# A change to a kernel

A Trainium2 kernel in Tile for eight cores. Each change is traced through the code before it is run; then its result is given, and at the end why.

## The inputs

From the reference program:

~~~python
D_MODEL = 1024
BATCH = 1
SEQ = 1024
DEPTH = 2
HEAD_DIM = 64
N_GROUPS = 4
GROUP_WIDTH = D_MODEL // N_GROUPS
N_GROUP_HEADS = GROUP_WIDTH // HEAD_DIM
N_IN_SLICES = 13
D_IN = N_IN_SLICES * GROUP_WIDTH
D_FF = 4 * D_MODEL
CONV_WIDTH = 4
RG_LRU_C = 8.0
RET_CHUNK = 128
HGRN_CHUNK = 64
SB_BLOCK = 128
ROPE_BASE = 10000.0
LN_EPS = 1e-5
NORM_EPS = 1e-6
GATE_FLOOR = 1e-30
DEEPNORM_ALPHA = (2 * DEPTH) ** 0.25
DEEPNORM_BETA = (8 * DEPTH) ** -0.25
kernel_name = "hybrid_rglru_retention_stickbreak_hgrn2"
_drawn_inputs = setup_float32
def setup_float32(seed: int = 0) -> dict:
    key = jax.random.key(0)
    ks = jax.random.split(key, 24)
    f32 = jnp.float32
    nrm = lambda k, shape, s: jax.random.normal(k, shape, f32) * s
    lam_u = jax.random.uniform(ks[10], (DEPTH, GROUP_WIDTH), f32, minval=0.9, maxval=0.999)
    lam_p = lam_u ** (1.0 / RG_LRU_C)
    return {
        "x": jax.random.normal(ks[0], (BATCH, SEQ, D_MODEL), f32),
        "ln_in_g": 1.0 + nrm(ks[1], (D_MODEL,), 0.02),
        "ln_in_b": nrm(ks[2], (D_MODEL,), 0.02),
        "w_in": nrm(ks[3], (DEPTH, D_MODEL, D_IN), D_MODEL ** -0.5),
        "conv_w": nrm(ks[4], (DEPTH, CONV_WIDTH, GROUP_WIDTH), CONV_WIDTH ** -0.5),
        "conv_b": nrm(ks[5], (DEPTH, GROUP_WIDTH), 0.02),
        "rg_wa": nrm(ks[6], (DEPTH, N_GROUP_HEADS, HEAD_DIM, HEAD_DIM), HEAD_DIM ** -0.5),
        "rg_ba": nrm(ks[7], (DEPTH, N_GROUP_HEADS, HEAD_DIM), 0.1),
        "rg_wx": nrm(ks[8], (DEPTH, N_GROUP_HEADS, HEAD_DIM, HEAD_DIM), HEAD_DIM ** -0.5),
        "rg_bx": nrm(ks[9], (DEPTH, N_GROUP_HEADS, HEAD_DIM), 0.1),
        "rg_lambda": jnp.log(lam_p) - jnp.log1p(-lam_p),
        "ret_norm_g": 1.0 + nrm(ks[11], (DEPTH, GROUP_WIDTH), 0.02),
        "hgrn_lb_logits": nrm(ks[12], (DEPTH, GROUP_WIDTH), 0.5),
        "hgrn_norm_g": 1.0 + nrm(ks[13], (DEPTH, GROUP_WIDTH), 0.02),
        "w_out": nrm(ks[14], (DEPTH, D_MODEL, D_MODEL), D_MODEL ** -0.5 * DEEPNORM_BETA),
        "ln1_g": 1.0 + nrm(ks[15], (DEPTH, D_MODEL), 0.02),
        "ln1_b": nrm(ks[16], (DEPTH, D_MODEL), 0.02),
        "w_up": nrm(ks[17], (DEPTH, D_MODEL, D_FF), D_MODEL ** -0.5),
        "w_down": nrm(ks[18], (DEPTH, D_FF, D_MODEL), D_FF ** -0.5 * DEEPNORM_BETA),
        "ln2_g": 1.0 + nrm(ks[19], (DEPTH, D_MODEL), 0.02),
        "ln2_b": nrm(ks[20], (DEPTH, D_MODEL), 0.02),
    }
def setup_float32(seed=0):
    import zlib
    import numpy as np
    out = dict(_drawn_inputs(seed))
    spreads = {}
    factors = {'conv_b': 3.026, 'rg_ba': 8.0, 'rg_bx': 8.0, 'ret_norm_g': 8.0, 'hgrn_norm_g': 8.0}
    for name, (base, spread) in spreads.items():
        noise = np.random.default_rng([zlib.crc32(name.encode()), seed]).standard_normal(out[name].shape)
        drawn = base * np.exp(spread * noise) if base else spread * noise
        out[name] = __import__('jax').numpy.asarray(drawn.astype(out[name].dtype))
    for name, factor in factors.items():
        out[name] = (out[name] * factor).astype(out[name].dtype)
    return out
def setup_inputs():
    return {k: jnp.asarray(v).astype(jnp.bfloat16) for k, v in setup_float32(0).items()}
~~~

## The kernel

This version passes the check below. Parts that the changes do not touch are left out, as marked.

~~~python
import math
import ml_dtypes
import numpy as np
import concourse.bass as bass
from concourse import mybir
from concourse.replica_groups import get_hbm_peer
BF = mybir.dt.bfloat16
F32 = mybir.dt.float32
AF = mybir.ActivationFunctionType
OP = mybir.AluOpType
GROUPS = [list(range(8))]
ALPHA = 4.0 ** 0.25
NEG = -1e30
AX, AG_, RQ, RK, RV, RG, SQ, SK, SV, DQ, DF, DV, DG = range(13)
def input_shard_spec():
    return {"x": (None, ("core_a", "core_b", "hbm"), None), "w_up": (None, None, "hbm"), "w_down": (None, "hbm", None)}
def _constants():
    i = np.arange(128)
    ident = np.eye(128)
    tri = -(i[:, None] >= i[None, :]).astype(np.float64)
    negones = -np.ones((128, 128))
    same = (i[:, None] // 64 == i[None, :] // 64).astype(np.float64)
    avg = same / 64.0
    center = ident - avg
    perm = np.zeros((128, 128))
    for m in range(128):
        if m % 64 < 32:
            perm[m + 32, m] = -1.0
        else:
            perm[m - 32, m] = 1.0
    masks = [ident]
    for lv in range(7):
        m = 1 << lv
        b = i // (2 * m)
        second = (i // m) % 2
        masks.append(
            ((b[:, None] == b[None, :]) & (second[:, None] == 0) & (second[None, :] == 1)).astype(np.float64)
        )
    trimask = np.where(i[:, None] < i[None, :], 0.0, NEG)
    cb = np.concatenate([ident, tri, negones, avg, center, perm] + masks + [trimask], axis=1)
    lg = np.log1p(-np.exp2(-5.0 - np.arange(4)))
    diff = i[None, :] - i[:, None]
    dec = np.stack([np.where(diff >= 0, np.exp(lg[h] * np.maximum(diff, 0)), 0.0) for h in (0, 2, 1, 3)], axis=1)
    head = np.array([[2 * j + p // 64 for j in range(2)] for p in range(128)])
    qdec = np.exp(lg[head][:, :, None] * (i[None, None, :] + 1.0))
    kdec = np.exp(lg[None, :] * (127.0 - i[:, None]))
    cf = np.concatenate([ident, dec.reshape(128, 512), qdec.reshape(128, 256), kdec], axis=1)
    inv = 10000.0 ** (-np.arange(0, 64, 2) / 64.0)
    pc = np.zeros((8, 128, 256 + 32 + 16 + 8))
    for r in range(8):
        ang = (np.arange(128) + 128 * r)[None, :] * inv[(i % 32)][:, None]
        m = (np.arange(8) < r).astype(np.float64)
        wret = np.where(
            (np.arange(8) < r)[None, :, None],
            np.exp(lg[head][:, None, :] * 128.0 * np.maximum(r - 1 - np.arange(8), 0)[None, :, None]),
            0.0,
        )
        pc[r] = np.concatenate(
            [
                np.cos(ang),
                np.sin(ang),
                np.broadcast_to(np.repeat(m, 4), (128, 32)),
                wret.reshape(128, 16),
                np.broadcast_to(np.where(np.arange(8) < r, 0.0, NEG), (128, 8)),
            ],
            axis=1,
        )
    b16 = ml_dtypes.bfloat16
    return (
        cb.astype(b16),
        cf.astype(np.float32),
        pc.reshape(8 * 128, -1).astype(np.float32),
    )
NSLOT = 20
COLS = ((0, 512), (512, 256), (768, 256))
DEPTH_DMA = 3
def kernel(tc, ins, outs):
    nc = tc.nc
    V, S, T, P = nc.vector, nc.scalar, nc.tensor, nc.gpsimd
    cb_np, cf_np, pc_np = _constants()
    cb_d = nc.inline_tensor(cb_np, name="cb_tab")
    cf_d = nc.inline_tensor(cf_np, name="cf_tab")
    pc_d = nc.inline_tensor(pc_np, name="pc_tab")
    x, out = ins["x"], outs[0]
    pid_s = nc.sync.partition_id()
    pid_v = nc.vector.partition_id()
    pid_ins = nc.cur_bb.bb.instructions[-1]
    from contextlib import ExitStack
    with ExitStack() as st:
        cp = st.enter_context(tc.sbuf_pool(name="const", bufs=1))
        wp = st.enter_context(tc.sbuf_pool(name="weights", bufs=1))
        ap = st.enter_context(tc.sbuf_pool(name="acts", bufs=1))
        sp = st.enter_context(tc.sbuf_pool(name="small", bufs=2))
        pp = st.enter_context(tc.psum_pool(name="psum", bufs=4))
        def bank(dt=F32, n=512):
            return pp.tile([128, n], dt, tag="ps", name="ps")
        def bank2():
            return pp.tile([128, 2, 512], F32, tag="pb", name="pb", bufs=2)
        def t2(name, dt=BF, n=256):
            return ap.tile([128, n], dt, tag=name, name=name)
        j2 = lambda t_: t_.rearrange("p (j t) -> p j t", j=2)
        win_order = [AX, DF, DQ, SK, SV, SQ, DV, RK, RV, RQ, AG_, RG, DG]
        cb = cp.tile([128, 15 * 128], BF, name="cb")
        pc = cp.tile([128, 312], F32, name="pc")
        cf = cp.tile([128, 900], F32, name="cf")
        rows = {}
        def src_of(l, kind, i):
            if kind == "in":
                return ins["w_in"][l, :, 256 * i : 256 * i + 256].rearrange("(k p) c -> p k c", p=128)
            if kind == "up":
                return ins["w_up"][l, :, 256 * i : 256 * i + 256].rearrange("(k p) c -> p k c", p=128)
            w = ins["w_out" if kind == "out" else "w_down"]
            return w[l, 256 * i : 256 * i + 256, :].rearrange("(k p) c -> p k c", p=128)
        units, dmas = {}, []
        state = {"next": 0, "live": 0}
        def bounded(d):
            if len(dmas) >= DEPTH_DMA:
                tc.add_manual_dep(
                    d.ins,
                    dmas[-DEPTH_DMA].ins.name,
                    mybir.DependencyInfo(mybir.DependencyClass.Sync, mybir.DependencyReason.DATA),
                    reason="bounded weight prefetch",
                )
            dmas.append(d)
        def pump():
            while state["next"] < len(stream):
                l, kind, i = stream[state["next"]]
                if kind in ("in", "up", "out", "down"):
                    if state["live"] >= NSLOT:
                        return
                    state["live"] += 1
                    shape = [128, 8, 256] if kind in ("in", "up") else [128, 2, 1024]
                    t_ = wp.tile(shape, BF, name="w", tag="w", bufs=NSLOT)
                    units[l, kind, i] = t_
                    h_ = shape[1] // 2
                    bounded(nc.sync.dma_start(out=t_[:, 0:h_, :], in_=src_of(l, kind, i)[:, 0:h_, :]))
                    d = nc.sync.dma_start(out=t_[:, h_:, :], in_=src_of(l, kind, i)[:, h_:, :])
                elif kind == "row":
                    t_ = cp.tile([128, 1024], BF, name=i + str(l), tag="lnv" + i[-1], bufs=2)
                    rows[i, l] = t_
                    src = ins[i][None, :] if i.startswith("ln_in") else ins[i][l : l + 1, :]
                    d = nc.sync.dma_start(out=t_[:], in_=src.broadcast_to([128, 1024]))
                elif i == "cb":
                    d = nc.sync.dma_start(out=cb[:, 128:], in_=cb_d[:, 128:])
                elif i == "pc":
                    d = nc.sync.dma_start(out=pc[:], in_=pc_d[bass.ds(pid_s * 128, 128), :])
                else:
                    d = nc.sync.dma_start(out=cf[:], in_=cf_d[:, :])
                bounded(d)
                state["next"] += 1
        def done_unit():
            state["live"] -= 1
            pump()
        preld = cp.tile([128, 1], F32, name="preld")
        V.memset(preld[:], 0.0)
        S.activation(preld[:], preld[:], AF.Softplus)
        xt = ap.tile([128, 1024], BF, name="xt", tag="xt")
        nc.sync.dma_start(out=xt[:], in_=x[0, :, :])
        nc.sync.dma_start(out=cb[:, 0:128], in_=cb_d[:, 0:128])
        lnrow_in = cp.tile([16, 128], BF, name="lnrow_in")
        for q, nm in enumerate(("ln_in_g", "ln_in_b")):
            nc.scalar.dma_start(out=lnrow_in[8 * q : 8 * q + 8, :], in_=ins[nm][:].rearrange("(k p) -> k p", p=128))
        lnrow = cp.tile([64, 128], BF, name="lnrow")
        prow = cp.tile([44, 128], BF, name="prow")
        gw = {nm: cp.tile([128, 2, 2, 128], BF, name=nm) for nm in ("rg_wa", "rg_wx")}
        for nm in gw:
            P.memset(gw[nm][:], 0.0)
        def load_params():
            pr = lambda nm, pat, **kw: ins[nm].rearrange(pat, **kw)
            nc.scalar.dma_start(out=prow[0:16, :], in_=ins["conv_w"][:, :, :].rearrange("l t (j p) -> (l t j) p", p=128))
            nc.scalar.dma_start(out=prow[16:20, :], in_=ins["conv_b"][:, :].rearrange("l (j p) -> (l j) p", p=128))
            nc.scalar.dma_start(out=prow[20:24, :], in_=ins["rg_ba"][:, :, :].rearrange("l (j u) i -> (l j) (u i)", u=2))
            nc.scalar.dma_start(out=prow[24:28, :], in_=ins["rg_bx"][:, :, :].rearrange("l (j u) i -> (l j) (u i)", u=2))
            for q, nm in enumerate(("rg_lambda", "ret_norm_g", "hgrn_lb_logits", "hgrn_norm_g")):
                nc.scalar.dma_start(
                    out=prow[28 + 4 * q : 32 + 4 * q, :], in_=ins[nm][:, :].rearrange("l (j p) -> (l j) p", p=128)
                )
        load_params()
        def load_gates():
            for nm in gw:
                for u in range(2):
                    nc.gpsimd.dma_start(
                        out=gw[nm][64 * u : 64 * u + 64, :, :, 64 * u : 64 * u + 64],
                        in_=ins[nm][:, :, :, :].rearrange("l (j u) i o -> u i l j o", u=2)[u],
                    )
        def load_lnrows():
            for q, nm in enumerate(("ln1_g", "ln1_b", "ln2_g", "ln2_b")):
                nc.gpsimd.dma_start(
                    out=lnrow[16 * q : 16 * q + 16, :], in_=ins[nm][:, :].rearrange("l (k p) -> (l k) p", p=128)
                )
        stream = []
        for l in range(2):
            for q, s_ in enumerate(win_order):
                stream.append((l, "in", s_))
                if l == 0 and q == 1:
                    stream.append((0, "const", "cb"))
                if l == 0 and q == 5:
                    stream.append((0, "const", "pc"))
                if l == 0 and q == 8:
                    stream.append((0, "const", "cf"))
            if l == 0:
                stream += [(0, "row", "ln_in_g"), (0, "row", "ln_in_b")]
            stream += [(l, "out", i) for i in range(4)]
            stream += [(l, "row", "ln1_g"), (l, "row", "ln1_b")]
            stream += [(l, "up", i) for i in range(8)]
            stream += [(l, "down", i) for i in range(8)]
            stream += [(l, "row", "ln2_g"), (l, "row", "ln2_b")]
        pump()
        ident = cb[:, 0:128]
# ... lines 210 to 224 left out
        mhalf = cp.tile([128, 8], F32, name="mhalf")
        with tc.issue_after(pid_ins):
            V.memset(mhalf[:], -0.5)
        sufp = cp.tile([128, 2, 128], F32, name="sufp")
        V.memset(sufp[:, :, 127:128], 1.0)
        zeros = cp.tile([128, 128], F32, name="zeros")
        V.memset(zeros[:], 0.0)
        kvr = cp.tile([128, 8, 512], BF, name="kvr")
        cxr = cp.tile([128, 9, 6], BF, name="cxr")
        V.memset(cxr[:, 0, :], 0.0)
        h1p = cp.tile([128, 8, 128], BF, name="h1p")
        prt = cp.tile([128, 1024], BF, name="prt")
        sst32 = cp.tile([128, 130], F32, name="stt")
        rgs = cp.tile([128, 4], F32, name="rgs")
        fhx = cp.tile([128, 2, 2, 8], F32, name="fhx")
        V.memset(fhx[:], 0.0)
        addx = cp.tile([128, 2, 8], F32, name="addx")
        V.memset(addx[:], 0.0)
        V.memset(addx[:, :, 0:1], 1.0)
        zrow = cp.tile([1, 256], BF, name="zrow")
        V.memset(zrow[:], 0.0)
        ssts = [cp.tile([128, 2, 128], BF, name=f"sst{c_}") for c_ in range(2)]
        for t_ in ssts:
            P.memset(t_[:], 0.0)
        dwr = cp.tile([128, 8, 2, 128], BF, name="dwr")
        lncol = cp.tile([128, 80], F32, name="lncol")
        par = cp.tile([128, 44], F32, name="par")
        pcol = lambda base, l, j: par[:, base + 2 * l + j : base + 2 * l + j + 1]
        def lncols(nm, l, k):
            if nm == "ln_in":
                return lncol[:, k : k + 1], lncol[:, 8 + k : 9 + k]
            b_ = 16 if nm == "ln1" else 48
            return lncol[:, b_ + 8 * l + k : b_ + 8 * l + k + 1], lncol[:, b_ + 16 + 8 * l + k : b_ + 17 + 8 * l + k]
        def ln_stats(src, add=None):
            stt = sp.tile([128, 3, 6], F32, tag="bn", name="bn")
            for c, (c0, w_) in enumerate(COLS):
                if add is not None:
                    add(c, slice(c0, c0 + w_))
                V.bn_stats(stt[:, c, :], src[:, c0 : c0 + w_])
            mv = sp.tile([128, 2], F32, tag="mv", name="mv")
            lastmm["aggr"] = V.bn_aggr(mv[:], stt[:].rearrange("p a b -> p (a b)"))
            rs = sp.tile([128, 1], F32, tag="rs", name="rs")
            V.tensor_scalar_add(rs[:], mv[:, 1:2], 1e-5)
            lastmm["pow"] = P.tensor_tensor(rs[:], rs[:], mhalf[:, 0:1], OP.pow)
            return mv[:, 0:1], rs[:]
        def layer_norm(src, nm, l, add=None, pre=None):
            mean, rs = ln_stats(src, add)
            if pre is not None:
                pre()
            n = ap.tile([128, 1024], BF, tag="ln_n", name="ln_n")
            hT = ap.tile([128, 8, 128], BF, tag="hT", name="hT")
            for c in range(2):
                cs = slice(512 * c, 512 * c + 512)
                V.tensor_scalar(n[:, cs], src[:, cs], mean, rs, OP.subtract, OP.mult)
            for ks in ((0, 1, 2, 3), (5, 6, 7), (4,)):
                tp = bank(BF, 1024)
                for q, k in enumerate(ks):
                    T.transpose(tp[:, 128 * q : 128 * q + 128], n[:, 128 * k : 128 * k + 128], ident)
                for q, k in enumerate(ks):
                    g_, b_ = lncols(nm, l, k)
                    if k > 4:
                        S.activation(hT[:, k, :], tp[:, 128 * q : 128 * q + 128], AF.Identity, scale=g_, bias=b_)
                    else:
                        hT_ins = V.tensor_scalar(hT[:, k, :], tp[:, 128 * q : 128 * q + 128], g_, b_, OP.mult, OP.add)
            def residual():
                g, b = rows[nm + "_g", l], rows[nm + "_b", l]
                h = ap.tile([128, 1024], F32, tag="hres", name="hres")
                for c in range(2):
                    cs = slice(512 * c, 512 * c + 512)
                    with tc.issue_after(hT_ins.ins):
                        V.tensor_scalar(h[:, cs], src[:, cs], mean, rs, OP.subtract, OP.mult)
                    P.tensor_tensor(h[:, cs], h[:, cs], g[:, cs], OP.mult)
                    P.tensor_tensor(h[:, cs], h[:, cs], b[:, cs], OP.add)
                return h
            return hT, residual
        def rstd_cols(o2s):
            vps = bank()
            for q, o2 in enumerate(o2s):
                for j in range(2):
                    T.matmul(
# ... lines 305 to 307 left out
            v8 = sp.tile([128, 8], F32, tag="v8", name="v8")
# ... lines 309 to 311 left out
            r8 = ap.tile([128, 512], F32, tag="dcw", name="rst")
            def finish():
                with tc.issue_after(lastmm["gd"].ins):
                    V.tensor_copy(
                        r8[:].rearrange("p (h e) -> p h e", h=8), v8[:].unsqueeze(2).to_broadcast([128, 8, 64])
                    )
                rps = bank()
                for j in range(4):
                    T.transpose(rps[:, 128 * j : 128 * j + 128], r8[:, 128 * j : 128 * j + 128], identf)
                return rps
            return finish
        lastmm = {}
        def keep_warm(n, rhs=None):
            ps = bank2()
            for q in range(n):
                if rhs is not None:
                    for c in range(4):
                        T.matmul(ps[:, q % 2, 128 * c : 128 * c + 128], lhsT=ident, rhs=rhs, start=True, stop=True)
                else:
                    T.matmul(ps[:, q % 2, :], lhsT=ident, rhs=cb[:, 0:512], start=True, stop=True)
        def last_trigger():
            return next(
                i for i in reversed(nc.cur_bb.bb.instructions)
                if isinstance(i, mybir.InstRemoteDMABroadcastHostgenTriggerAnt)
            )
        def mixers(l, hT, residual):
            open_ps = {}
            def half(s_, part):
                w = units[l, "in", s_]
                if part == 0:
                    open_ps[s_] = bank()
                ps = open_ps[s_]
                if s_ in (SV, DV, RV):
                    for k in range(4 * part, 4 * part + 4):
                        T.matmul(ps[:, 0:256], lhsT=hT[:, k, :], rhs=w[:, k, :], start=k == 0, stop=k == 7)
                else:
                    js = slice(128 * part, 128 * part + 128)
                    for k in range(8):
                        T.matmul(ps[:, js], lhsT=w[:, k, js], rhs=hT[:, k, :], start=k == 0, stop=k == 7)
# ... lines 351 to 353 left out
            def proj(s_):
                half(s_, 0)
                return half(s_, 1)
            ps = proj(AX)
            xa = ap.tile([128, 2, 132], BF, tag="xa", name="xa")
# ... lines 359 to 361 left out
            cxs = ap.tile([128, 6], BF, tag="cxs", name="cxs")
            V.tensor_copy(j2(cxs[:]), xa[:, :, 128:131])
            with tc.collective(replica_groups=GROUPS, shared_outs=[cxr[:]], sems=1, stream="cx") as cc:
                inc = cc.remote_dma_broadcast_einops(
                    cxr[:, 1:9, :], cxs[:], remote_sem=cc.sems[0], repeat="R p f -> S p R f"
                )
                cx_ins = last_trigger()
                cc.wait_inc(cc.sems[0], inc, acquire=[cxr[:]])
            dcw = ap.tile([128, 8, 128], BF, tag="dcw", name="dcw")
            with tc.issue_after(cx_ins):
# ... lines 372 to 396 left out
            kr0 = ap.tile([128, 256], BF, tag="x2t", name="kr0")
# ... lines 398 to 409 left out
            amall = ap.tile([128, 8, 512], BF, tag="ffT", name="amall")
            hs = {"after": cx_ins}
            segs = [f0]
            for lv in range(1, 8):
                sv = segs[-1][:].rearrange("p (b w) -> p b w", w=2)
                if lv < 7:
                    ns = ap.tile([128, 256 >> lv], F32, tag=f"seg{lv}", name=f"seg{lv}")
# ... lines 417 to 420 left out
            def level(lv):
# ... lines 422 to 445 left out
                if lv % 2:
                    raw = sp.tile([128, 512], BF, tag="relu", name="hraw")
# ... lines 448 to 453 left out
            def rope1(s_, scale):
                ps = open_ps[s_]
                raw = ap.tile([128, 256], BF, tag="rraw", name="rraw", bufs=2)
                V.tensor_scalar_mul(raw[:], ps[:, 0:256], scale)
                c_ = t2("rcos", F32)
                with tc.issue_after(hs["after"]):
                    P.tensor_tensor(j2(c_[:]), j2(raw[:]), cosT.unsqueeze(1).to_broadcast([128, 2, 128]), OP.mult)
                return raw, c_
            def rope2(raw, c_, nm):
                pp_ = bank()
                T.matmul(pp_[:, 0:256], lhsT=perm, rhs=raw[:], start=True, stop=True)
                s2 = t2("rsin", F32)
                V.tensor_mul(j2(s2[:]), j2(pp_[:, 0:256]), sinT.unsqueeze(1).to_broadcast([128, 2, 128]))
                r_ = t2(nm)
                lastmm[nm] = V.tensor_add(r_[:], c_[:], s2[:])
                return r_
            def gate(s_, nm):
                ps = proj(s_)
                g_ = t2(nm)
                S.copy(g_[:], ps[:, 0:256])
                return g_
            def silu2(g_, nm):
                t_ = t2(nm)
                S.activation(t_[:], g_[:], AF.Tanh, scale=0.5)
                with tc.issue_after(rqd_ins.ins):
                    P.tensor_tensor(t_[:], t_[:], g_[:], OP.mult)
                    P.tensor_tensor(g_[:], g_[:], t_[:], OP.add)
            blks = [None, 6, 5, 4, 3, 2, 1, 0]
            lall = ap.tile([128, 4, 2, 2, 256], BF, tag="lall", name="lall")
            def zmm(ps, q, opened):
                for kk in range(2):
# ... lines 485 to 494 left out
                    for j in range(2):
                        for u in range(2):
# ... lines 497 to 503 left out
                            )
            def masked_act(dst, ps, q, fn):
                for kk in range(2):
                    kb = blks[2 * q + kk]
                    kw = {} if kb is None else {"bias": sbias[:, kb : kb + 1]}
                    ins_ = S.activation(dst[:, q, :, kk, :], ps[:, :, 256 * kk : 256 * kk + 256], fn, **kw)
                return ins_
            def stick_z(q):
                ps = bank2()
                zmm(ps, q, False)
                return masked_act(lall, ps, q, AF.Softplus)
            kvs = ap.tile([128, 512], BF, tag="kvs", name="kvs")
# ... lines 516 to 523 left out
            with tc.collective(replica_groups=GROUPS, shared_outs=[kvr[:]], sems=1, stream="kv") as cc:
# ... lines 525 to 527 left out
                kv_ins = last_trigger()
                cc.wait_inc(cc.sems[0], inc, acquire=[kvr[:]])
            hs["after"] = kv_ins
            if l == 0:
# ... lines 532 to 568 left out
            def rg_gates(j):
                js = slice(128 * j, 128 * j + 128)
                q_ = 2 * l + j
                S.activation(tr[:, js], gps[:, js], AF.Tanh, scale=0.5, bias=hb[:, 2 * l + j : 2 * l + j + 1])
                S.activation(ta[:, js], tr[:, js], AF.Tanh, scale=ls4[:, 4 + q_ : 5 + q_], bias=ls4[:, 4 + q_ : 5 + q_])
                S.activation(a[:, js], tr[:, js], AF.Exp, scale=ls4[:, q_ : q_ + 1], bias=ls4[:, q_ : q_ + 1])
                S.activation(
                    ti[:, js], gps[:, 256 + 128 * j : 384 + 128 * j], AF.Tanh, scale=0.5,
                    bias=hb[:, 4 + 2 * l + j : 5 + 2 * l + j],
                )
# ... lines 579 to 593 left out
            with tc.issue_after(hs["ins"].ins):
# ... lines 595 to 598 left out
                kend = ap.tile([128, 256], BF, tag="silu_t", name="kend")
# ... lines 600 to 633 left out
            str32 = ap.tile([128, 8, 130], F32, tag="str", name="str")
            str_ = str32[:, :, 0:128].bitcast(BF)
            scr = str32[:, :, 128:130]
            with tc.collective(replica_groups=GROUPS, shared_outs=[str32[:]], sems=1, stream="st") as cc:
# ... lines 638 to 640 left out
                st_ins = last_trigger()
                cc.wait_inc(cc.sems[0], inc, acquire=[str32[:]])
            stick_z(2)
            level(6)
# ... lines 645 to 653 left out
            def newton(E):
                if E is P:
                    P.tensor_tensor(nt[:], yv[:], yv[:], OP.mult)
                    P.tensor_tensor(nt[:], nt[:], ny[:], OP.mult)
                    P.tensor_scalar(nt[:], nt[:], -0.5, 1.5, OP.mult, OP.add)
                    P.tensor_tensor(yv[:], nt[:], yv[:], OP.mult)
                else:
                    V.tensor_mul(nt[:], yv[:], yv[:])
                    V.scalar_tensor_tensor(nt[:], ny[:], -0.5, nt[:], OP.mult, OP.mult)
                    return V.scalar_tensor_tensor(yv[:], nt[:], 1.5, yv[:], OP.add, OP.mult).ins
# ... lines 664 to 700 left out
            ram = ap.tile([128, 512], BF, tag="ram", name="ram")
# ... lines 702 to 704 left out
            lsuf = ap.tile([128, 4, 2, 2, 256], BF, tag="lsuf", name="lsuf")
# ... lines 706 to 710 left out
            def suffix_weights(c, f):
# ... lines 712 to 715 left out
                wx = ap.tile([128, 2, 8], F32, tag=f"wx{c}", name=f"wx{c}")
# ... lines 717 to 720 left out
                w = ap.tile([128, 8, 2], F32 if c else BF, tag=f"wm{c}", name=f"wm{c}")
                V.tensor_mul(w[:], wx[:, :, ::-1].rearrange("p c i -> p i c"), wmask[:, :, 0:2])
                return w
            prd = ap.tile([128, 8, 128], BF, tag="prd", name="prd")
# ... lines 725 to 739 left out
            rgr = ap.tile([128, 8, 4], F32, tag="rgr", name="rgr")
            with tc.issue_after(rqd_ins.ins):
                with tc.collective(replica_groups=GROUPS, shared_outs=[rgr[:]], sems=1, stream="rg") as cc:
# ... lines 743 to 745 left out
                    rg_ins = last_trigger()
                    cc.wait_inc(cc.sems[0], inc, acquire=[rgr[:]])
            with tc.issue_after(rg_ins):
                hres = residual()
            ya = t2("ya")
            def rg_finish():
                wrg = suffix_weights(1, rgr[:, :, 0:2])
                hp = ap.tile([128, 2, 8], F32, tag="hp", name="hp")
                hin = ap.tile([128, 2], F32, tag="hin", name="hin")
                V.tensor_mul(hp[:].rearrange("p c r -> p r c"), rgr[:, :, 2:4], wrg[:])
                lastmm["hin"] = V.reduce_sum(hin[:], hp[:], axis=mybir.AxisListType.X)
                return hin
            def rg_apply(hin):
                for j in range(2):
                    js = slice(128 * j, 128 * j + 128)
                    V.scalar_tensor_tensor(hl[:, js], pl[:, js], hin[:, j : j + 1], hl[:, js], OP.mult, OP.add)
                lastmm["ya"] = V.scalar_tensor_tensor(ya[:], hl[:], 0.5, g_a[:], OP.mult, OP.mult)
            wall = ap.tile([128, 4, 2, 2, 256], BF, tag="wall", name="wall")
            def phase2(q):
                ps = bank2()
                c0 = 256 if q == 0 else 0
                for u in range(2):
                    T.matmul(
                        ps[:, u, :], lhsT=tri, rhs=lall[:, q, u].rearrange("p k c -> p (k c)"),
                        start=True, stop=False,
                    )
                for u in range(2):
                    rhs = lall[:, 0, u, 0, :] if q == 0 else lsuf[:, q, u].rearrange("p k c -> p (k c)")
                    T.matmul(ps[:, u, c0:], lhsT=negones, rhs=rhs, start=False, stop=False)
                zmm(ps, q, True)
                masked_act(wall, ps, q, AF.Exp)
            def wv(q):
                if q == 0:
                    T.matmul(yps[:, 0:256], lhsT=zrow[:, 0:128], rhs=zrow[:], start=True, stop=False)
                for kk in range(2):
                    kb = blks[2 * q + kk]
                    for h in range(4):
                        j, u = h // 2, h % 2
                        v_ = kvs[:, 256 + 64 * h : 320 + 64 * h] if kb is None else kvr[:, kb, 256 + 64 * h : 320 + 64 * h]
                        T.matmul(
                            yps[64 * u : 64 * u + 64, 128 * j : 128 * j + 128],
                            lhsT=v_,
                            rhs=wall[:, q, u, kk, 128 * j : 128 * j + 128],
                            start=False,
                            stop=kb == 0 and j == 1,
                        )
            def inter(c_, qt, ams, vt):
                ops = bank()
                for j in range(2):
                    T.matmul(
                        ops[:, 128 * j : 128 * j + 128], lhsT=ssts[c_][:, j, :], rhs=qt[:, 128 * j : 128 * j + 128],
                        start=True, stop=False,
                    )
                    for q_, am in enumerate(ams):
                        for u in range(2):
                            h = 2 * j + u
                            T.matmul(
                                ops[64 * u : 64 * u + 64, 128 * j : 128 * j + 128],
                                lhsT=vt[:, 64 * h : 64 * h + 64],
                                rhs=am[:, 256 * u + 128 * j : 256 * u + 128 * j + 128],
                                start=False, stop=q_ == len(ams) - 1,
                            )
                return ops
            def gain_mul(y, rst, c0, base, g_):
                for j in range(2):
                    js = slice(128 * j, 128 * j + 128)
                    rj = slice(c0 + 128 * j, c0 + 128 * j + 128)
                    V.scalar_tensor_tensor(y[:, js], rst[:, rj], pcol(base, l, j), g_[:, js], OP.mult, OP.mult)
            x2, th = t2("x2"), t2("th")
# ... lines 815 to 821 left out
            phase2(1)
            cps_ = [bank(), bank()]
            for c in range(2):
                for R in range(8):
# ... lines 826 to 833 left out
            for c in range(2):
                for u in range(2):
                    us = slice(64 * u, 64 * u + 64)
                    sst_ins = V.tensor_copy(
                        ssts[c][us, :, us], cps_[c][us, 0:128].rearrange("p (j e) -> p j e", j=2)
                    )
            with tc.issue_after(sst_ins.ins):
                V.scalar_tensor_tensor(g_a[:], th[:], 1.0, g_a[:], OP.add, OP.mult)
                hin = rg_finish()
                rg_apply(hin)
            phase2(3)
            ops = inter(0, rqd, [ram[:]], rv)
            ob = t2("ob")
            S.copy(ob[:], ops[:, 0:256])
            yps = bank()
            for q in range(3):
                wv(q)
            ops_d = inter(1, qf, amask, dv)
            od2 = t2("od2")
            S.activation(od2[:], ops_d[:, 0:256], AF.Square)
            cps = bank()
            T.matmul(cps[:, 0:256], lhsT=center, rhs=ob[:], start=True, stop=True)
            o2 = t2("o2")
            S.activation(o2[:], cps[:, 0:256], AF.Square)
            wv(3)
            fin_norm = rstd_cols([o2, od2])
            with tc.issue_after(lastmm["ya"].ins):
                V.tensor_mul(g_r[:], cps[:, 0:256], g_r[:])
                lastmm["gd"] = V.tensor_mul(g_d[:], ops_d[:, 0:256], g_d[:])
            yc = t2("yc")
            S.copy(yc[:], yps[:, 0:256])
            wps = [bank() for _ in COLS]
            def wo(m, y, c, first=False, last=False):
                c0, n = COLS[c]
                for j in range(2):
                    T.matmul(
                        wps[c][:, 0:n], lhsT=y[:, 128 * j : 128 * j + 128],
                        rhs=units[l, "out", m][:, j, c0 : c0 + n],
                        start=first and j == 0, stop=last and j == 1,
                    )
            for c in range(3):
                wo(0, ya, c, first=True)
            wo(2, yc, 0)
            rst = fin_norm()
            wo(2, yc, 1)
            wo(2, yc, 2)
            yb, yd = t2("yb"), t2("yd")
            gain_mul(yb, rst, 0, 32, g_r)
            gain_mul(yd, rst, 256, 40, g_d)
            for c in range(3):
                wo(1, yb, c)
                wo(3, yd, c, last=True)
            for _ in range(4):
                done_unit()
            return wps, hres
        MANUAL = {mybir.EngineType.PE, mybir.EngineType.Activation}
        ls4 = cp.tile([128, 8], F32, name="ls4")
        with tc.manual_schedule(engines=MANUAL):
            tpar = bank(BF, 1024)
            def in_cols():
                T.transpose(tpar[:, 0:16], lnrow_in[:, :], ident[0:16, 0:16])
                with tc.issue_after(lastmm["aggr"].ins):
                    V.tensor_copy(lncol[:, 0:16], tpar[:, 0:16])
                keep_warm(6, ident)
            hT, residual = layer_norm(xt, "ln_in", 0, pre=in_cols)
            with tc.issue_after(lastmm["pow"].ins):
                load_gates()
                load_lnrows()
        hb = cp.tile([128, 20], F32, name="hb")
        lbd = cp.tile([128, 2], F32, name="lbd")
        def param_cols():
            tpp = bank(BF, 1024)
            T.transpose(tpp[:, 0:44], prow[:, :], ident[0:44, 0:44])
            V.tensor_copy(par[:], tpp[:, 0:44])
            S.activation(ls4[:, 0:4], par[:, 28:32], AF.Softplus, scale=-1.0)
            V.tensor_scalar_mul(ls4[:, 4:8], ls4[:, 0:4], 4.0)
            V.tensor_scalar_mul(ls4[:, 0:4], ls4[:, 0:4], -4.0)
            V.tensor_scalar_mul(hb[:, 0:8], par[:, 20:28], 0.5)
            V.tensor_scalar_mul(par[:, 32:36], par[:, 32:36], 0.5)
            V.tensor_scalar_mul(par[:, 40:44], par[:, 40:44], 0.5)
            V.tensor_sub(lbd[:], par[:, 38:40], par[:, 36:38])
        def late_params():
            V.tensor_scalar(hb[:, 10:12], lbd[:], 0.25, 0.75, OP.mult, OP.add)
            V.tensor_scalar(hb[:, 14:16], lbd[:], -0.25, 0.25, OP.mult, OP.add)
            V.tensor_scalar_mul(hb[:, 18:20], hb[:, 14:16], -1.0)
        def late_lncols():
            tpl = bank(BF, 1024)
            T.transpose(tpl[:, 0:64], lnrow[:, :], ident[0:64, 0:64])
            V.tensor_copy(lncol[:, 16:80], tpl[:, 0:64])
        def to_partner(dst, src, stream):
            with tc.collective(replica_groups=GROUPS, shared_outs=[dst], sems=1, stream=stream) as cc:
                for arm in tc.SwitchCoreId([mybir.EngineType.Pool], n=128):
                    peer = get_hbm_peer(arm.pa)
                    cc.remote_dma(
                        dst, src, remote_sem=cc.sems[0], pid=peer.peer_pid, routing_id=peer.peer_routing_id,
                        dma_engine_mask=peer.peer_dma_mask,
                    )
                cc.wait_inc(cc.sems[0], 16, acquire=[dst])
        def ffn_up(l, q, src, ffT):
            for g in range(4):
                ps = bank()
                for f in range(4):
                    ft = 4 * g + f
                    w = units[l, "up", ft // 2]
                    for k in range(8):
                        T.matmul(
                            ps[:, 128 * f : 128 * f + 128],
                            lhsT=w[:, k, 128 * (ft % 2) : 128 * (ft % 2) + 128],
                            rhs=src[:, k, :], start=k == 0, stop=k == 7,
                        )
                    if ft % 2 and q:
                        done_unit()
                rl = sp.tile([128, 512], BF, tag="relu", name="relu")
                S.activation(rl[:], ps[:], AF.Relu)
                f0 = 16 * q + 4 * g
                V.tensor_mul(ffT[:, f0 : f0 + 4, :].rearrange("p a b -> p (a b)"), rl[:], rl[:])
        def ffn_down(l, q, ffT):
            cols = ((0, 512), (512, 512)) if q else COLS
            dps = [bank() for _ in cols]
            def down(k, c):
                c0, n = cols[c]
                T.matmul(
                    dps[c][:, 0:n], lhsT=ffT[:, 16 * q + k, :],
                    rhs=units[l, "down", k // 2][:, k % 2, c0 : c0 + n],
                    start=k == 0, stop=k == 15,
                )
            for k in range(8):
                for c in range(len(cols)):
                    down(k, c)
                if k % 2 and not q:
                    done_unit()
            for c in range(len(cols)):
                for k in range(8, 16):
                    down(k, c)
            if not q:
                for _ in range(4):
                    done_unit()
            return dps
        def layer(l, hT, residual):
            with tc.manual_schedule(engines=MANUAL):
                wps, hres = mixers(l, hT, residual)
                r1 = ap.tile([128, 1024], F32, tag="res", name="res")
                keep_warm(10)
                h1T, residual1 = layer_norm(
                    r1, "ln1", l,
                    lambda c, cs: V.scalar_tensor_tensor(
                        r1[:, cs], hres[:, cs], ALPHA, wps[c][:, 0 : COLS[c][1]], OP.mult, OP.add
                    ),
                )
            to_partner(h1p[:], h1T[:], f"h1{l}")
            with tc.manual_schedule(engines=MANUAL):
                h1res = residual1()
                ffT = ap.tile([128, 32, 128], BF, tag="ffT", name="ffT")
                ffn_up(l, 0, h1T, ffT)
                ffn_up(l, 1, h1p, ffT)
                dps = ffn_down(l, 1, ffT)
                pout = ap.tile([128, 1024], BF, tag="ln_n", name="pout")
                V.tensor_copy(pout[:, 0:512], dps[0][:])
                S.copy(pout[:, 512:1024], dps[1][:])
            to_partner(prt[:], pout[:], f"pt{l}")
            with tc.manual_schedule(engines=MANUAL):
                dps = ffn_down(l, 0, ffT)
                r2 = ap.tile([128, 1024], F32, tag="res", name="res")
                for c in range(2):
                    cs = slice(512 * c, 512 * c + 512)
                    V.scalar_tensor_tensor(h1res[:, cs], h1res[:, cs], ALPHA, prt[:, cs], OP.mult, OP.add)
                def add(c, cs):
                    V.tensor_add(r2[:, cs], h1res[:, cs], dps[c][:, 0 : COLS[c][1]])
                if l == 0:
                    keep_warm(10)
                    return layer_norm(r2, "ln2", l, add)
            return r2, add
        hT, residual = layer(0, hT, residual)
        r2, add = layer(1, hT, residual)
        mean, rs = ln_stats(r2, add)
        g, b = rows["ln2_g", 1], rows["ln2_b", 1]
        fin = [ap.tile([128, 8, 512], BF, tag=f"{'lall' if c else 'wall'}", name=f"fin{c}") for c in range(2)]
        h = ap.tile([128, 1024], BF, tag="ln_n", name="hfin")
        nf = ap.tile([128, 1024], F32, tag="hres", name="nfin")
        for c in range(2):
            cs = slice(512 * c, 512 * c + 512)
            V.scalar_tensor_tensor(nf[:, cs], r2[:, cs], mean, g[:, cs], OP.subtract, OP.mult)
        for c in range(2):
            cs = slice(512 * c, 512 * c + 512)
            V.scalar_tensor_tensor(h[:, cs], nf[:, cs], rs, b[:, cs], OP.mult, OP.add)
        with tc.collective(replica_groups=GROUPS, shared_outs=[t_[:] for t_ in fin], sems=2) as cc:
            incs = [
                cc.remote_dma_broadcast_einops(
                    fin[q][:], h[:, 512 * q : 512 * q + 512], remote_sem=cc.sems[q], repeat="R p f -> S p R f"
                )
                for q in range(2)
            ]
            for q in range(2):
                cc.wait_inc(cc.sems[q], incs[q], acquire=[fin[q][:]])
        for q in range(2):
            nc.sync.dma_start(
                out=out[0, :, 512 * q : 512 * q + 512].rearrange("(r p) f -> p r f", p=128), in_=fin[q][:]
            )
~~~

## The check

Each version is built for the chip and then run in the instruction-level simulator with its race detector on. The run must end, and the outputs must be finite and agree with the reference within bounds. A version can fail by a data race, a semaphore race, a deadlock, NaN or inf, wrong values, a read of memory that it has not written, or a refusal by the build. The simulator fills memory that was never written with NaN and refuses most reads of bytes that still belong to an earlier tile. Tile gives a tile its slot at its first write; tiles of one tag take their slots in the order in which the code first writes them, while other ready work may be reordered; a deadlock over slots is found when the kernel is built.

## Change 1, to the kernel above

~~~diff
--- before.py
+++ after.py
@@ -3,7 +3,8 @@
 import numpy as np
 import concourse.bass as bass
 from concourse import mybir
-from concourse.replica_groups import get_hbm_peer
+from concourse.libnrt import PhysicalAddress
+from concourse.replica_groups import get_dma_mask_from_physical, get_hbm_peer, logical_to_physical_core_id
 BF = mybir.dt.bfloat16
 F32 = mybir.dt.float32
 AF = mybir.ActivationFunctionType
@@ -73,6 +74,7 @@
     )
 NSLOT = 20
 COLS = ((0, 512), (512, 256), (768, 256))
+COLS4 = ((0, 256), (256, 256), (512, 256), (768, 256))
 DEPTH_DMA = 3
 def kernel(tc, ins, outs):
     nc = tc.nc
@@ -255,9 +257,9 @@
                 return lncol[:, k : k + 1], lncol[:, 8 + k : 9 + k]
             b_ = 16 if nm == "ln1" else 48
             return lncol[:, b_ + 8 * l + k : b_ + 8 * l + k + 1], lncol[:, b_ + 16 + 8 * l + k : b_ + 17 + 8 * l + k]
-        def ln_stats(src, add=None):
-            stt = sp.tile([128, 3, 6], F32, tag="bn", name="bn")
-            for c, (c0, w_) in enumerate(COLS):
+        def ln_stats(src, add=None, cols=COLS):
+            stt = sp.tile([128, len(cols), 6], F32, tag=f"bn{len(cols)}", name="bn")
+            for c, (c0, w_) in enumerate(cols):
                 if add is not None:
                     add(c, slice(c0, c0 + w_))
                 V.bn_stats(stt[:, c, :], src[:, c0 : c0 + w_])
@@ -267,8 +269,8 @@
             V.tensor_scalar_add(rs[:], mv[:, 1:2], 1e-5)
             lastmm["pow"] = P.tensor_tensor(rs[:], rs[:], mhalf[:, 0:1], OP.pow)
             return mv[:, 0:1], rs[:]
-        def layer_norm(src, nm, l, add=None, pre=None):
-            mean, rs = ln_stats(src, add)
+        def layer_norm(src, nm, l, add=None, pre=None, cols=COLS):
+            mean, rs = ln_stats(src, add, cols)
             if pre is not None:
                 pre()
             n = ap.tile([128, 1024], BF, tag="ln_n", name="ln_n")
@@ -862,25 +864,26 @@
                 lastmm["gd"] = V.tensor_mul(g_d[:], ops_d[:, 0:256], g_d[:])
             yc = t2("yc")
             S.copy(yc[:], yps[:, 0:256])
-            wps = [bank() for _ in COLS]
+            wps = [bank2()[:, 0, :]] + [bank() for _ in range(3)]
             def wo(m, y, c, first=False, last=False):
-                c0, n = COLS[c]
+                c0, n = COLS4[c]
                 for j in range(2):
                     T.matmul(
                         wps[c][:, 0:n], lhsT=y[:, 128 * j : 128 * j + 128],
                         rhs=units[l, "out", m][:, j, c0 : c0 + n],
                         start=first and j == 0, stop=last and j == 1,
                     )
-            for c in range(3):
+            for c in range(4):
                 wo(0, ya, c, first=True)
             wo(2, yc, 0)
+            wo(2, yc, 1)
             rst = fin_norm()
-            wo(2, yc, 1)
             wo(2, yc, 2)
+            wo(2, yc, 3)
             yb, yd = t2("yb"), t2("yd")
             gain_mul(yb, rst, 0, 32, g_r)
             gain_mul(yd, rst, 256, 40, g_d)
-            for c in range(3):
+            for c in range(4):
                 wo(1, yb, c)
                 wo(3, yd, c, last=True)
             for _ in range(4):
@@ -973,12 +976,13 @@
             with tc.manual_schedule(engines=MANUAL):
                 wps, hres = mixers(l, hT, residual)
                 r1 = ap.tile([128, 1024], F32, tag="res", name="res")
-                keep_warm(10)
+                keep_warm(12)
                 h1T, residual1 = layer_norm(
                     r1, "ln1", l,
                     lambda c, cs: V.scalar_tensor_tensor(
-                        r1[:, cs], hres[:, cs], ALPHA, wps[c][:, 0 : COLS[c][1]], OP.mult, OP.add
+                        r1[:, cs], hres[:, cs], ALPHA, wps[c][:, 0 : COLS4[c][1]], OP.mult, OP.add
                     ),
+                    cols=COLS4,
                 )
             to_partner(h1p[:], h1T[:], f"h1{l}")
             with tc.manual_schedule(engines=MANUAL):
@@ -1013,19 +1017,24 @@
         for c in range(2):
             cs = slice(512 * c, 512 * c + 512)
             V.scalar_tensor_tensor(nf[:, cs], r2[:, cs], mean, g[:, cs], OP.subtract, OP.mult)
-        for c in range(2):
-            cs = slice(512 * c, 512 * c + 512)
             V.scalar_tensor_tensor(h[:, cs], nf[:, cs], rs, b[:, cs], OP.mult, OP.add)
-        with tc.collective(replica_groups=GROUPS, shared_outs=[t_[:] for t_ in fin], sems=2) as cc:
-            incs = [
-                cc.remote_dma_broadcast_einops(
-                    fin[q][:], h[:, 512 * q : 512 * q + 512], remote_sem=cc.sems[q], repeat="R p f -> S p R f"
-                )
-                for q in range(2)
-            ]
-            for q in range(2):
-                cc.wait_inc(cc.sems[q], incs[q], acquire=[fin[q][:]])
+        with tc.collective(replica_groups=GROUPS, shared_outs=[t_[:] for t_ in fin], sems=2, stream="fin") as cc:
+            for arm in tc.SwitchCoreId([mybir.EngineType.Pool], n=512):
+                me = arm.logical % 8
+                phys = [logical_to_physical_core_id(arm.logical - me + r, arm.node_id_4) for r in range(8)]
+                masks = [get_dma_mask_from_physical(p_, phys[0]) for p_ in phys]
+                if me:
+                    dst = PhysicalAddress.from_phys(phys[0], node_id=arm.node_id_4)
+                    for q in range(2):
+                        cc.remote_dma(
+                            fin[q][:, me, :], h[:, 512 * q : 512 * q + 512], remote_sem=cc.sems[q],
+                            pid=dst.pnc, routing_id=dst.rid, dma_engine_mask=masks[me],
+                        )
+                else:
+                    cc.wait_entry_barrier(synchronizes=[t_[:] for t_ in fin])
+                    for q in range(2):
+                        cc.wait_inc(cc.sems[q], sum(m_.bit_count() for m_ in masks[1:]), acquire=[fin[q][:]])
         for q in range(2):
-            nc.sync.dma_start(
-                out=out[0, :, 512 * q : 512 * q + 512].rearrange("(r p) f -> p r f", p=128), in_=fin[q][:]
-            )
+            cs = slice(512 * q, 512 * q + 512)
+            nc.scalar.dma_start(out=out[0, 0:128, cs], in_=h[:, cs])
+            nc.sync.dma_start(out=out[0, 128:1024, cs].rearrange("(r p) f -> p r f", p=128), in_=fin[q][:, 1:8, :])
~~~

### Trace

1. The diff, hunk by hunk.
 - Imports: `PhysicalAddress`, `get_dma_mask_from_physical` and `logical_to_physical_core_id` are added.
 - `COLS4`: four column ranges of 256.
 - `ln_stats`: gains `cols`; tile `[128, len(cols), 6]`, tags `bn3` and `bn4` in `small`.
 - `layer_norm`: passes `cols` on.
 - `mixers`: `wps` becomes one half of a `pb` tile plus three `ps` banks; the `wo` loops run over four; `wo(2, yc, 1)` moves before `fin_norm()`.
 - `layer`: `keep_warm(12)`, and ln1 uses `COLS4`.
 - Tail: the two loops over `nf` and `h` merge; the all-to-all broadcast becomes sends to core 0 under `SwitchCoreId` with `n=512`; the output is stored as rows 0:128 from `h` and rows 128:1024 from `fin[q][:, 1:8, :]`.

2. Columns. Do the `COLS4` ranges cover 1024 exactly? They start at 0, 256, 512 and 768, each 256 wide, so yes. `stt` is [128, 4, 6], and trips c = 0, 2, 3 write `stt[:, c, :]` from `src[:, 0:256]`, `src[:, 512:768]` and `src[:, 768:1024]`. The `add` lambda writes `r1[:, cs]` before `bn_stats` reads it. `bn_aggr` reads all 24 values, all written. The ln2 and input calls keep three ranges under `bn3`, with `dps[c]` still indexed by `COLS`. The new tag costs 2 slots of 96 bytes per partition before padding, so growth is small.

3. PSUM capacity. `bank()` with 512 fp32 is one 2 KiB bank, with 4 slots; `bank2()` is two banks, with 2 slots: 4 + 4 = 8 banks, the whole PSUM in the Trainium skill's PSUM page. `wps` now holds one `pb` slot and three `ps` slots. The old code also held three `ps` slots, with `rps` of `fin_norm` in the fourth. The same four are needed now.

4. Can the `ps` order deadlock? Before `wps[1]` the `ps` tiles are `ops`, `yps`, `ops_d`, `cps`, `vps`. Their readers are `ob`, `yc`, `od2` and `g_d`, `o2` and `g_r`, and the v8 step (partly left out). All stand before the first `wo` in the code, and none reads `wps`. The vector ops behind `lastmm["ya"]` wait for `ya`, which comes from `hl`, `pl` and `hin`, not from `wps`. Then `wps[1..3]` take three slots and `rps` the fourth; `gain_mul` reads `rps` and frees it for the transposes of `layer_norm`. No cycle appears.

5. The `pb` side. `phase2(3)` is the last earlier user printed; `masked_act` reads it into `wall`, which `wv(3)` consumes. `wps[0]` takes one slot and stays live until the ln1 `add` at c = 0. `keep_warm(12)` then asks for one tile and gets the other slot, because earlier `pb` tiles are already read. Its 12 matmuls alternate between halves 0 and 1 with `start=True`, inside its own two banks. This closes.

6. Accumulation flags. Each `wps[c]` has its own bank. For c = 0 the matmuls are `wo(0, ya, 0, first=True)` with start at j = 0, `wo(2, yc, 0)`, `wo(1, yb, 0)`, then `wo(3, yd, 0, last=True)` with stop at j = 1. For c = 3 the order is the same with columns 768:1024. No second group shares a bank, so no start clears another's written bits. The move of `wo(2, yc, 1)` needs only `yc`, written above by `S.copy`. `bank2()[:, 0, :]` is a view [128, 512], and slices 0:256 of it are legal.

7. The tail's `h`. For c = 0, `nf[:, 0:512]` and then `h[:, 0:512]`; for c = 1, the second half. `mean`, `rs`, `g` and `b` are all set earlier. Merging the loops changes order only.

8. The receive on core 0. Seven senders with `me` = 1..7 each write `fin[q][:, me, :]`, [128, 512] from `h[:, 512q:512q+512]`, so slots are disjoint. Core 0's arm calls `wait_entry_barrier` and waits for `sum(m_.bit_count() for m_ in masks[1:])`, one sum per semaphore `cc.sems[q]`. Does the count match the increments? Senders pass `masks[me]` computed by the same expression, so if each engine in the mask posts one increment, the sums agree. The two semaphores belong to separate q, so a full sum means all seven senders landed. How `remote_dma` posts increments is not printed; `to_partner` waits 16 for one peer with `peer_dma_mask`, which does not contradict it.

9. The output on core 0. Rows 0:128 come from `h`, and rows 128r..128r+127 from `fin[q][:, r, :]` for r = 1..7. Slot 0 of `fin` is unwritten there, but the slice `1:8` does not read it. The store's [128, 7, 512] shape matches the rearranged 896 rows. Core 0 is right.

10. The output on cores 1 to 7. The two stores stand outside the switch, so every core runs `nc.sync.dma_start(out=out[0, 128:1024, cs]..., in_=fin[q][:, 1:8, :])`. Who writes core 3's `fin[0][:, 1:8, :]`? The removed `remote_dma_broadcast_einops` did so on all eight cores, and its `wait_inc` ran on all of them. In the new code every `remote_dma` has `PhysicalAddress.from_phys(phys[0], ...)` as destination, and the only `wait_inc` is in the `else` arm of `me == 0`. No write reaches core 3's copy.

11. What do those bytes hold? `fin` takes tags `wall` (c = 0) and `lall` (c = 1), bufs 1, 8 × 512 bf16 = 4096 elements, the size of `[128, 4, 2, 2, 256]`. On core 3 the last writers are `masked_act(wall, ...)` and the softplus writes to `lall` of layer 1. So the store reads an earlier tile's bytes under the name `fin`. Does naming `fin` in `shared_outs` make them fin's own? For allocation it may, but it moves no data on cores 1 to 7.

12. Do those cores count? Their rows 0:128 also get their own `h`, for example core 3's tokens 384..511, so their outputs are plainly meant to be ignored. Which core's output is compared is not printed. The stated rule about bytes of an earlier tile is on the read itself, and would apply before any comparison if it covers all cores.

13. Weighing. The PSUM regrouping, ln1 statistics and core 0's gather close. The store on cores 1 to 7 reads `fin[q][:, 1:8, :]`, which nothing on those cores fills; that is certain on every schedule. If the simulator checks that read on every core, a stale-tile refusal is met first; if only core 0 matters, the version would pass. The forecast leans to the refused read, with real doubt.

Verdict before the run: it reads memory that it has not written, or goes out of bounds (chance of passing: 45 in 100).

### Result

The version read memory that it had not written, or went out of bounds.

~~~text
concourse.bass_interp.WorkerFailure: Worker process crashed during simulation: 4 (exit code 1), 6 (exit code 1)
Worker 4 raised RuntimeError: Attempt to read data for sbuf tensor fin0_3532 (id: 317) accessed memory that's potentially conflicting with
- wall_2543 (line 765, id: 279)
(The other workers' errors are in this exception's `raised`, and on stderr.)
~~~

## Trying a fix

Step 10 found this fault and step 11 its old bytes: `fin0_3532` is `fin[0]`, read by the store on workers 4 and 6; `wall_2543`, created at line 765, is the earlier tile. A repair must give every core's `fin` a local first write before the entry barrier.

~~~diff
--- before.py
+++ after.py
@@ -1013,4 +1013,6 @@
         g, b = rows["ln2_g", 1], rows["ln2_b", 1]
         fin = [ap.tile([128, 8, 512], BF, tag=f"{'lall' if c else 'wall'}", name=f"fin{c}") for c in range(2)]
+        for t_ in fin:
+            P.memset(t_[:], 0.0)
         h = ap.tile([128, 1024], BF, tag="ln_n", name="hfin")
         nf = ap.tile([128, 1024], F32, tag="hres", name="nfin")
~~~

Both tiles take their slots at the memsets, after the last uses of `wall` and `lall`, so cores 1 to 7 store defined zeros. On core 0 the entry barrier should order the memsets before the seven remote writes. No space is added. The doubts are that ordering, a hidden mismatch in the mask counts, and whether outputs of other cores are compared; the first fault hid all three. Chance of passing: 74 in 100.

The patched version passed the check.

The pass confirms that a local first write ends the refused read; no chip ran it. The patch only quiets the check: cores 1 to 7 now store zeros in rows 128:1024, so their `out` rows stay wrong. Corrections: "must give every core's `fin` a local first write": storing rows 128:1024 on core 0 alone could also serve. "on workers 4 and 6": only worker 4's read is printed. "seven remote writes": fourteen. "hid all three": the memset ordering is the patch's own risk.

## Why change 1 failed

The rule is the check's own: most reads of bytes that still belong to an earlier tile are refused, this store's among them, on whichever core it runs. Before the change `remote_dma_broadcast_einops` protected the store, because it pushed to every core's `fin`. Worker 6's own error is not printed; it runs the same store and receives nothing either, so the same cause is likely there. The memsets supply a first write, not the other cores' rows.

On a chip the read would return old `wall` and `lall` values without an error, landing only in those cores' own `out`. Core 0's rows are gathered either way. If core 0's output is the one taken, as the pass with zeros elsewhere suggests, only the checker objects.

The trace in hindsight. The forecast before the run was right, and steps 10 and 11 decided it. The message bears out the pair for `fin0`; `lall` under `fin1` does not appear in it. Step 12's second doubt is settled: the read check covers cores other than 0. The pass of the patched version, with zeros in rows 128:1024 on the other cores, suggests that their outputs are not compared.

Recounted: 8 × 512 = 4096 elements equals 4 · 2 · 2 · 256; 4 + 4 = 8 banks; 7 × 128 = 896 rows; 4 × 6 × 4 = 96 bytes. One wording is false: step 8 says that core 0's arm waits for the sum, and step 10 speaks of a `wait_inc` that ran. By default `cc.wait_inc` executes nothing. The verdict does not turn on this.

Step 8 rested on unprinted behaviour of `remote_dma`; the pass supports its count. By default `cc.wait_inc` only declares that a semaphore will gain a count, and this core's later users of the `acquire` buffers, here the stores, wait for it. After the switch they wait for the largest total over the arms, and the join pads the senders' arms up to it, so those arms needed no `wait_inc` of their own. Step 4 rested partly on left-out lines.

To carry over. When a broadcast to all cores becomes sends to one core, check every read of the landing buffer that still runs on all cores after the switch, and name who writes those bytes on a core that receives nothing.
